# A change to a kernel

A Trainium2 kernel in raw Bass. Each change is traced through the code before it is run; then its result is given, and at the end why.

## The inputs

From the reference program:

~~~python
D_MODEL = 1024
BATCH = 1
SEQ = 256
DEPTH = 1
DEC_BATCH = 8
DEC_SEQ = 1
PAST_LEN = 2048
PAGE_SIZE = 128
GDN_HEADS = 4
GDN_DK = 128
GDN_DV = 128
CONV_WIDTH = 4
GDN_CHUNK = 64
MLA_HEADS = 4
MLA_NOPE = 128
MLA_ROPE = 64
MLA_V = 128
MLA_Q_RANK = 384
MLA_KV_RANK = 256
ROPE_THETA = 10000.0
Q_BLOCK = 128
MLA_SCALE = (MLA_NOPE + MLA_ROPE) ** -0.5
MEM_TOKENS = 256
X_HEADS = 4
X_HEAD_DIM = D_MODEL // X_HEADS
N_EXPERTS = 32
TOP_K = 4
D_FF = D_MODEL
SWIGLU_LIMIT = 7.0
SWIGLU_ALPHA = 1.702
NORM_EPS = 1e-6
GDN_QK_W = GDN_HEADS * GDN_DK
GDN_V_W = GDN_HEADS * GDN_DV
CONV_CH = 2 * GDN_QK_W + GDN_V_W
MLA_OUT_W = MLA_HEADS * MLA_V
MIX_WIDTH = GDN_V_W + MLA_OUT_W
IN_SPLITS = (CONV_CH, GDN_V_W, GDN_HEADS, GDN_HEADS, MLA_Q_RANK, MLA_KV_RANK, MLA_ROPE)
IN_COLS = CONV_CH + GDN_V_W + 2 * GDN_HEADS + MLA_Q_RANK + MLA_KV_RANK + MLA_ROPE
kernel_name = 'hybrid_gdn_mla_xmem_moe_step'
~~~

The reference program's inputs, by name, type and shape:

~~~text
x_prompt: float32 [1, 256, 1024]
x_sample: float32 [8, 1, 1024]
state_gdn: float32 [1, 8, 4, 128, 128]
state_conv: float32 [1, 8, 3, 1536]
cache_latent: float32 [160, 1, 128, 256]
cache_krope: float32 [160, 1, 128, 64]
page_table: int32 [8, 16]
cache_mem_k: float32 [1, 8, 256, 4, 256]
cache_mem_v: float32 [1, 8, 256, 4, 256]
mem_prompt: float32 [1, 256, 1024]
norm_mix: float32 [1, 1024]
w_in: float32 [1, 1024, 2760]
conv_w: float32 [1, 4, 1536]
a_log: float32 [1, 4]
dt_bias: float32 [1, 4]
gdn_norm: float32 [1, 128]
q_norm: float32 [1, 384]
w_uq: float32 [1, 384, 4, 192]
kv_norm: float32 [1, 256]
w_uk: float32 [1, 256, 4, 128]
w_uv: float32 [1, 256, 4, 128]
w_out: float32 [1, 1024, 1024]
norm_x: float32 [1, 1024]
mem_norm: float32 [1, 1024]
w_xq: float32 [1, 1024, 1024]
w_xk: float32 [1, 1024, 1024]
w_xv: float32 [1, 1024, 1024]
w_xo: float32 [1, 1024, 1024]
norm_ffn: float32 [1, 1024]
w_router: float32 [1, 1024, 32]
b_router: float32 [1, 32]
w_e1: float32 [1, 32, 1024, 2048]
b_e1: float32 [1, 32, 2048]
w_e2: float32 [1, 32, 1024, 1024]
b_e2: float32 [1, 32, 1024]
norm_final: float32 [1024]
~~~

## The kernel

This version passes the check below. Parts that the changes do not touch are left out, as marked.

~~~python
from contextlib import ExitStack
import numpy as np
import concourse.bass as bass
from concourse import mybir
F32 = mybir.dt.float32
BF16 = mybir.dt.bfloat16
I32 = mybir.dt.int32
ALU = mybir.AluOpType
ACT = mybir.ActivationFunctionType
AX = mybir.AxisListType.X
P = 128
D = 1024
KD = D // P
SEQ, DEC = 256, 8
TOK = SEQ + DEC
NT = 3
ROWS = (P, P, DEC)
H = 4
CHUNK = 64
CONV = 1536
CB = CONV // P
TAPS = 4
REST = 1224
Z0, B0, A0, CQ0, CKV0, KR0 = 0, 512, 516, 520, 904, 1160
# ... lines 25 to 30 left out
XD = 256
MEM = 256
NE, TOPK = 32, 4
# ... lines 34 to 49 left out
ARENA = 45680
CACHED = (PAST // P) * (KVR + ROPE)
AT_WIN, AT_HEADS, AT_HIST = 0, 22528, 44032
# ... lines 53 to 84 left out
        self.sem, self.n = sem, 0
    def link(self, eng, ins):
        self.n += 1
        ins.then_inc(self.sem, 1)
        eng.wait_ge(self.sem, self.n)
class Arena:
    def __init__(self, tensor, at):
        self.tensor, self.at = tensor, at
    def take(self, shape, dt=F32):
        n = int(np.prod(shape[1:])) * (2 if dt is BF16 else 4) // 4
        ap = self.tensor[0:shape[0], self.at:self.at + n]
        self.at += n
        assert self.at <= self.tensor.shape[1], self.at
        if dt is not F32:
            ap = ap.bitcast(dt)
        if len(shape) > 2:
            names = "abcd"[:len(shape) - 1]
            ap = ap.rearrange(f"p ({' '.join(names)}) -> p {' '.join(names)}", **{k: n for k, n in zip(names, shape[1:])})
        return ap
def rep(ap, shape):
    return ap.unsqueeze(len(ap.shape)).broadcast_to(shape)
# ... lines 106 to 109 left out
def build(nc, x_prompt, x_sample, state_gdn, state_conv, cache_latent, cache_krope, page_table,
# ... lines 111 to 117 left out
    def sem(name, lasting=False):
        s = nc.alloc_semaphore(name)
        if not lasting:
            recent.append(s)
        return s
# ... lines 123 to 132 left out
    arena = keep("arena", [P, ARENA])
    small = keep("small", [P, 64])
    ps = nc.alloc_psum_tensor("ps", [P, 8, 512], F32)
# ... lines 136 to 138 left out
    dve_chain, act_chain, pool_chain = (Chain(sem(n, True)) for n in ("dve_steps", "act_steps", "pool_steps"))
    stored = sem("outputs_stored", True)
    n_stored = [0]
# ... lines 142 to 144 left out
    const_loaded, x_loaded, vec_loaded = sem("const_loaded"), sem("x_loaded", True), sem("vec_loaded")
# ... lines 146 to 178 left out
    def norm_steps(tag, src, tiles, gain_at, ready, ready_at, at, dst=None, kept=None, banks=range(8)):
        squared, varied, rooted, scaled = (sem(f"{tag}_{n}") for n in ("squared", "varied", "rooted", "scaled"))
        turned, emptied = sem(f"{tag}_turned"), sem(f"{tag}_emptied")
# ... lines 182 to 186 left out
        def squares(act):
            act.wait_ge(ready, ready_at)
            for t in tiles:
                act_chain.link(act, nc.scalar.activation(junk[0:ROWS[t], :], src[0:ROWS[t], t, :], ACT.Square,
                                                        accum_out=small[0:ROWS[t], t:t + 1]))
# ... lines 192 to 199 left out
        def scale(dve, i):
            t, place = tiles[i], i % 2 if kept is None else i
# ... lines 202 to 204 left out
        def turn(pe, i):
            r, place = ROWS[tiles[i]], i % 2 if kept is None else i
# ... lines 207 to 222 left out
    def normed_transposed(tag, src, tiles, *rest_of, **named):
        squares, factors, scale, turn, take_out = norm_steps(tag, src, tiles, *rest_of, **named)
# ... lines 225 to 243 left out
    rest = heads.take([P, NT, REST])
    AT_STATES = heads.at
# ... lines 246 to 250 left out
    sig = heads.take([P, CB, TOK])
# ... lines 252 to 360 left out
    AT_SLOTS = 2 * CACHED
    keepers = Arena(arena, AT_STATES)
    st = keepers.take([P, DEC * H, P])
    otok = keepers.take([P, NT, H, P])
# ... lines 365 to 367 left out
    gw = keepers.take([P, 8, NT * H])
# ... lines 369 to 437 left out
    with nc.Block() as block:
# ... lines 439 to 458 left out
        def _(act):
# ... lines 460 to 463 left out
            nc.scalar.copy(small[:, 60:61], small[:, 12:13]).then_inc(ml["squared"], 1)
            act.wait_ge(ml["var"], 1)
            nc.scalar.activation(small[:, 18:24], small[:, 18:24], ACT.Sqrt).then_inc(ml["root"], 1)
            for h in range(H):
                act.wait_ge(ml["proj"], h + 1)
                nc.scalar.copy(qnT[:, h, :], ps[:, h, 0:TOK]).then_inc(ml["proj_moved"], 1)
            for h in range(H):
                act.wait_ge(ml["k_made"], h + 1)
                nc.scalar.copy(knT[:, h, :], ps[:, h, 0:SEQ]).then_inc(ml["k_moved"], 1)
# ... lines 473 to 476 left out
        def _(dve):
# ... lines 478 to 486 left out
            nc.vector.tensor_scalar(small[:, 21:24], small[:, 15:18], 1.0 / KVR, EPS, ALU.mult, ALU.add).then_inc(ml["var"], 1)
            dve.wait_ge(ml["root"], 1)
# ... lines 489 to 498 left out
            nc.vector.tensor_scalar(idx, idxf, float(P // NPAGE), c_(C_SUB, 1), ALU.mult, ALU.add).then_inc(ml["idx"], 1)
            for t in range(NT):
                r = ROWS[t]
                dve.wait_ge(ml["turned"], t + 1)
# ... lines 503 to 519 left out
        def _(pe):
# ... lines 521 to 524 left out
            for t in range(NT):
# ... lines 526 to 531 left out
                pe.transpose(ps[0:ROPE, 2 * t + 1, 2 * P:2 * P + r], kr[0:r, t, :], i).then_inc(ml["turned"], 1)
# ... lines 533 to 560 left out
    ap = {n: sem("att_" + n) for n in ("scored", "max", "exp", "probs", "turned", "pt_ready", "out")}
    with nc.Block() as block:
        @block.tensor
        def _(pe):
# ... lines 565 to 568 left out
            last.then_inc(ap["scored"], 1)
# ... lines 570 to 583 left out
            pe.wait_ge(ap["probs"], 1)
            for h in range(H):
                for j in range(3):
                    last = pe.transpose(ps[:, h, j * P:(j + 1) * P], sc[:, h, j * P:(j + 1) * P], ident)
                last.then_inc(ap["turned"], 1)
# ... lines 589 to 594 left out
        def _(dve):
# ... lines 596 to 602 left out
            dve.wait_ge(ap["scored"], 1)
# ... lines 604 to 615 left out
            dve.wait_ge(ap["exp"], 1)
            link(nc.vector.reciprocal(small[:, 38:46], small[:, 38:46]))
            nc.vector.tensor_tensor(sc[:, :, 0:P], sc[:, :, 0:P], rep(small[:, 38:42], [P, H, P]), ALU.mult)
            nc.vector.tensor_tensor(sc[:, :, P:384], sc[:, :, P:384], rep(small[:, 42:46], [P, H, SEQ]), ALU.mult).then_inc(ap["probs"], 1)
            for h in range(H):
                dve.wait_ge(ap["turned"], h + 1)
# ... lines 622 to 626 left out
        def _(act):
            act.wait_ge(ap["max"], 1)
            for h in range(H):
                for j, (a, b) in enumerate(((0, P), (P, 384))):
                    i = j * H + h
                    act_chain.link(act, nc.scalar.activation(sc[:, h, a:b], sc[:, h, a:b], ACT.Exp, bias=mx[:, i:i + 1], scale=MLA_SCALE,
                                                             accum_out=small[:, 38 + i:39 + i]))
            nc.scalar.copy(small[:, 60:61], small[:, 38:39]).then_inc(ap["exp"], 1)
# ... lines 635 to 640 left out
    sq = Arena(arena, AT_STATES).take([P, 2 * H, TOK])
# ... lines 642 to 648 left out
    with nc.Block() as block:
# ... lines 650 to 659 left out
        def _(act):
            nc.scalar.activation(sq[:, :, :], qkv[:, 0:2 * H, :], ACT.Square).then_inc(g1["squared"], 1)
# ... lines 662 to 667 left out
            nc.scalar.activation(gw[:, 2, :], gw[:, 1, :], ACT.Exp).then_inc(g1["exp"], 1)
            act.wait_ge(g1["plus1"], 1)
            nc.scalar.activation(gw[:, 3, :], gw[:, 2, :], ACT.Ln).then_inc(g1["ln"], 1)
            act.wait_ge(g1["sums"], 1)
            for t in range(2):
                nc.scalar.activation(qTe[:, t].rearrange("p h n -> p (h n)"), ps[:, 1 + t, :], ACT.Exp).then_inc(g1["rows_exp"], 1)
            act.wait_ge(g1["sums_read"], 1)
            nc.scalar.activation(eg[:, :], gsb[:, :], ACT.Exp).then_inc(g1["exp_sums"], 1)
            act.wait_ge(g1["row_min"], 1)
            nc.scalar.activation(decT[:, :, :, :], decT[:, :, :, :], ACT.Exp).then_inc(g1["dec_exp"], 1)
        @block.vector
        def _(dve):
# ... lines 680 to 688 left out
            nc.vector.reciprocal(rk, rk).then_inc(g1["inverted"], 1)
# ... lines 690 to 693 left out
            nc.vector.tensor_tensor(gw[:, 1, :], gw[:, 1, :], gw[:, 0, :], ALU.min).then_inc(g1["neg_abs"], 1)
            dve.wait_ge(g1["exp"], 1)
            nc.vector.tensor_scalar(gw[:, 2, :], gw[:, 2, :], 1.0, None, ALU.add).then_inc(g1["plus1"], 1)
# ... lines 697 to 724 left out
            dve.wait_ge(g1["turned"], 1)
# ... lines 726 to 736 left out
        def _(pe):
# ... lines 738 to 769 left out
            last.then_inc(g1["turned"], 1)
# ... lines 771 to 778 left out
    sa = {n: sem("smla_" + n, True) for n in ("even_turned", "odd_turned", "even_moved", "odd_moved", "scored", "max", "exp",
                                              "p_turned", "pt_moved", "pv_done", "acc_moved")}
    def sampled_pe(pe, k):
# ... lines 782 to 795 left out
        def score():
# ... lines 797 to 799 left out
            if sm_ == 0 and sb > 0:
                pe.wait_ge(sa["exp"], sb)
# ... lines 802 to 808 left out
            last.then_inc(sa["scored"], 1)
# ... lines 810 to 817 left out
        if b > 0 and m == 1:
            pe.wait_ge(sa["exp"], b)
# ... lines 820 to 833 left out
    def sampled_dve(dve, k):
        b, m = k // 4, k % 4
        if b > 0 and m == 1:
            dve.wait_ge(sa["scored"], 4 * b)
            dve_chain.link(dve, nc.vector.tensor_reduce(lmax[:, b - 1:b], ps[:, 7, :], AX, ALU.max))
            nc.vector.tensor_scalar(nmax[:, b - 1:b], lmax[:, b - 1:b], -MLA_SCALE, None, ALU.mult).then_inc(sa["max"], 1)
        for p in range(2 if b < DEC else 0):
            dve.wait_ge(sa["odd_turned"], 2 * k + p + 1)
            if k >= 2:
                dve.wait_ge(sa["scored"], k - 1)
# ... lines 844 to 847 left out
    def sampled_act(act, k):
        b, m = k // 4, k % 4
        def even(p):
            act.wait_ge(sa["even_turned"], 2 * k + p + 1)
            if k >= 2:
                act.wait_ge(sa["scored"], k - 1)
            nc.scalar.copy(KT[:, k % 2, p, 0:3 * P], ps[:, 5, 0:3 * P]).then_inc(sa["even_moved"], 1)
        if b < DEC:
            even(0)
        if b > 0 and m == 1:
# ... lines 858 to 860 left out
            nc.scalar.activation(Pb[:, :], ps[:, 7, :], ACT.Exp, bias=nmax[:, b - 1:b], scale=MLA_SCALE,
                                 accum_out=lsum[:, b - 1:b]).then_inc(sa["exp"], 1)
        if b < DEC:
            even(1)
        if b > 0 and m == 3:
            act.wait_ge(sa["pv_done"], b)
            nc.scalar.copy(acc[:, b - 1, :], ps[:, 4, 0:KVR]).then_inc(sa["acc_moved"], 1)
# ... lines 868 to 891 left out
    with nc.Block() as block:
# ... lines 893 to 922 left out
        def _(act):
            for m in range(1, LEVELS):
                for t in range(2):
# ... lines 926 to 928 left out
                    nc.scalar.copy(Y[:, t], ps[:, t, :].rearrange("p (h n) -> p h n", h=H)).then_inc(y_moved, 1)
# ... lines 930 to 969 left out
    with nc.Block() as block:
# ... lines 971 to 979 left out
        def _(dve):
            for i in range(NC):
# ... lines 982 to 991 left out
                for h in range(H):
# ... lines 993 to 996 left out
                    else:
                        last = nc.vector.scalar_tensor_tensor(S[:, h, :], S[:, h, :], eg[:, a:a + 1], made, ALU.mult, ALU.add)
# ... lines 999 to 1001 left out
            for t in range(2):
                dve.wait_ge(o_made, t + 1)
                dve_chain.link(dve, nc.vector.tensor_copy(otok[:, t], ps[:, t, :].rearrange("p (h n) -> p h n", h=H)))
                rows = slice(CHUNK if t == 0 else 0, P)
                nc.vector.tensor_tensor(otok[rows, t], otok[rows, t], ps[rows, 2 + t, :].rearrange("p (h n) -> p h n", h=H), ALU.add)
        @block.tensor
        def _(pe):
# ... lines 1009 to 1025 left out
                    sampled_pe(pe, k)
            pe.wait_ge(s_ready, NC)
            for t in range(2):
# ... lines 1029 to 1036 stand in the diff
            sp.wait_ge(sm["updated"], H)
# ... lines 1038 to 1043 stand in the diff
        def _(pool):
            for k in range(STEP_HEAD, STEP_REST):
                sampled_pool(pool, k)
        @block.vector
        def _(dve):
            link = lambda ins: dve_chain.link(dve, ins)
            q_s, k_s, v_s = (qkv[:, i * H:(i + 1) * H, SEQ:TOK] for i in range(3))
            egs = eg[:, G_SMP:G_SMP + 32].rearrange("p (h b) -> p h b", h=H)
# ... lines 1052 to 1057 stand in the diff
            link(nc.vector.tensor_tensor(dT[:, :, :], sqk[:, :, :, 1], egs, ALU.mult))
            link(nc.vector.tensor_tensor(dT[:, :, :], v_s, dT[:, :, :], ALU.subtract))
            link(nc.vector.tensor_tensor(dT[:, :, :], dT[:, :, :], bs, ALU.mult))
            link(nc.vector.tensor_tensor(pr[:, :, :], dT[:, :, :], ps[:, 0, 64:96].rearrange("p (h b) -> p h b", h=H), ALU.mult))
            link(nc.vector.tensor_tensor(oT[:, :, :], sqk[:, :, :, 0], egs, ALU.mult))
            nc.vector.tensor_tensor(oT[:, :, :], oT[:, :, :], pr[:, :, :], ALU.add).then_inc(sm["delta"], 1)
            sampled_dve(dve, STEP_HEAD + 1)
            dve.wait_ge(sm["turned"], 1)
            nc.vector.tensor_copy(kts[:, :, :], ps[0:DEC, 1, :].rearrange("p (h n) -> p h n", h=H))
            link(nc.vector.tensor_copy(dts[:, :, :], ps[0:DEC, 2, :].rearrange("p (h n) -> p h n", h=H)))
            nc.vector.tensor_copy(otok[0:DEC, 2], ps[0:DEC, 3, :].rearrange("p (h n) -> p h n", h=H))
            for h in range(H):
                nc.vector.tensor_tensor(delta[:, h], rep1(dts[:, h, :], [DEC, DEC, P]), rep(c_(C_ID, DEC, DEC), [DEC, DEC, P]), ALU.mult).then_inc(sm["blocks"], 1)
            for h in range(H):
                dve.wait_ge(sm["outer"], h + 1)
                for b in range(DEC):
                    s = st[:, b * H + h, :]
                    last = nc.vector.scalar_tensor_tensor(s, s, eg[:, G_SMP + 8 * h + b:G_SMP + 8 * h + b + 1],
                                                          ps[:, 2 * (h % 2) + b // 4, (b % 4) * P:(b % 4 + 1) * P], ALU.mult, ALU.add)
# ... lines 1077 to 1080 left out
        def _(pe):
# ... lines 1082 to 1094 left out
            last.then_inc(sm["turned"], 1)
            sampled_pe(pe, STEP_HEAD + 1)
            for h in range(H):
                pe.wait_ge(sm["blocks"], h + 1)
                if h >= 2:
                    pe.wait_ge(sm["updated"], h - 1)
                for j in range(2):
                    last = pe.matmul(ps[:, 2 * (h % 2) + j, :], kts[:, h, :], delta[:, h, 4 * j:4 * j + 4, :], start=True, stop=True)
# ... lines 1103 to 1109 stand in the diff
    wk, wv, wout, wxq, wxo = (weight(at) for at in (AT_WK, AT_WV, AT_WOUT, AT_WXQ, AT_WXO))
    memt = Arena(arena, AT_MEMT).take([P, 2, D])
# ... lines 1112 to 1119 stand in the diff
            sp.dma_start(wout, w_out[0].rearrange("(k p) n -> p k n", p=P)).then_inc(wout_loaded, 16)
            sp.wait_ge(sa["pv_done"], DEC)
            sp.dma_start(memt, mem_prompt[0].rearrange("(t p) d -> p t d", p=P)).then_inc(mem_loaded, 16)
            sp.dma_start(wk, w_xk[0].rearrange("(k p) n -> p k n", p=P)).then_inc(wkv_loaded, 16)
        @block.gpsimd
        def _(pool):
            for k in range(STEP_REST, STEPS):
# ... lines 1127 to 1133 stand in the diff
                sampled_act(act, k)
# ... lines 1135 to 1146 stand in the diff
            for t in range(NT):
                dve.wait_ge(gn["turned"], t + 1)
                nc.vector.tensor_scalar(yT[:, 0:H, cols(t)], ps[:, t, :].rearrange("p (h n) -> p h n", h=H)[:, :, 0:ROWS[t]],
# ... lines 1150 to 1153 left out
        def _(pe):
            pe.wait_ge(gn["ready"], 1)
            for t in range(NT):
                for h in range(H):
                    r = ROWS[t]
                    last = pe.transpose(ps[:, t, h * P:h * P + r], otok[0:r, t, h, :], c_(C_ID, r, r))
                last.then_inc(gn["turned"], 1)
            for k in range(STEP_REST, STEPS):
                sampled_pe(pe, k)
    jn = {n: sem("join_" + n) for n in ("turned", "max", "exp", "coef", "coef_turned", "ready", "summed", "out_ready", "out")}
    with nc.Block() as block:
        place = Arena(arena, AT_HEADS)
        m8 = place.take([DEC, 4, 32])
        l8 = place.take([DEC, 4, 32])
        own, top, tot, tmp8 = (place.take([DEC, H]) for _ in range(4))
        coef8 = place.take([DEC, 4, 32])
        part = place.take([DEC, 4, H])
        ownm = place.take([DEC, DEC, H])
        csel = place.take([P, DEC, H])
        oLT = place.take([P, 2, DEC, H])
        @block.sync
        def _(sp):
            sp.wait_ge(jn["summed"], 1)
            sp.dma_start(res[:, 0:2, :], x_prompt[0].rearrange("(t p) d -> p t d", p=P)).then_inc(x_loaded, 16)
            sp.dma_start(res[0:DEC, 2, :], x_sample[:, 0, :]).then_inc(x_loaded, 16)
            sp.wait_ge(stored, n_stored[0])
        @block.tensor
        def _(pe):
            pe.transpose(ps[0:DEC, 0, 0:P], lmax, ident)
            pe.transpose(ps[0:DEC, 0, P:2 * P], lsum, ident).then_inc(jn["turned"], 1)
# ... lines 1184 to 1189 left out
            pe.wait_ge(jn["ready"], 1)
# ... lines 1191 to 1201 left out
        def _(act):
            act.wait_ge(jn["max"], 1)
            nc.scalar.activation(part, part, ACT.Exp, scale=MLA_SCALE)
            nc.scalar.activation(own, own, ACT.Exp, scale=MLA_SCALE).then_inc(jn["exp"], 1)
        @block.vector
        def _(dve):
            link = lambda ins: dve_chain.link(dve, ins)
            link(nc.vector.tensor_reduce(own, snew.rearrange("p b h -> p h b"), AX, ALU.add))
            nc.vector.memset(coef8, 0.0)
            dve.wait_ge(jn["turned"], 1)
            nc.vector.tensor_copy(m8.rearrange("p i n -> p (i n)"), ps[0:DEC, 0, 0:P])
            link(nc.vector.tensor_copy(l8.rearrange("p i n -> p (i n)"), ps[0:DEC, 0, P:2 * P]))
            link(nc.vector.tensor_reduce(top, m8[:, :, 0:H].rearrange("p i h -> p h i"), AX, ALU.max))
# ... lines 1215 to 1217 left out
            dve.wait_ge(jn["exp"], 1)
            link(nc.vector.tensor_tensor(l8[:, :, 0:H], l8[:, :, 0:H], part, ALU.mult))
            link(nc.vector.tensor_reduce(tot, l8[:, :, 0:H].rearrange("p i h -> p h i"), AX, ALU.add))
            link(nc.vector.tensor_tensor(tot, tot, own, ALU.add))
            link(nc.vector.reciprocal(tot, tot))
            link(nc.vector.tensor_tensor(own, own, tot, ALU.mult))
            nc.vector.tensor_tensor(coef8[:, :, 0:H], part, rep1(tot, [DEC, 4, H]), ALU.mult)
            nc.vector.tensor_tensor(ownm, rep1(own, [DEC, DEC, H]), rep(c_(C_ID, DEC, DEC), [DEC, DEC, H]), ALU.mult).then_inc(jn["coef"], 1)
            dve.wait_ge(jn["coef_turned"], 1)
            link(nc.vector.tensor_copy(csel, rep(ps[:, 1, 0:DEC], [P, DEC, H])))
            link(nc.vector.tensor_copy(oLT, ps[:, 2, 0:64].rearrange("p (k b h) -> p k b h", k=2, b=DEC)))
            nc.vector.tensor_tensor(csel, csel, rep1(c_(C_HEAD, H), [P, DEC, H]), ALU.mult).then_inc(jn["ready"], 1)
            dve.wait_ge(jn["summed"], 1)
            nc.vector.tensor_tensor(oLT, oLT, ps[:, 3, 0:64].rearrange("p (k b h) -> p k b h", k=2, b=DEC), ALU.add).then_inc(jn["out_ready"], 1)
# ... lines 1232 to 1234 left out
    def add_projection(tag, src, w, loaded, at, beside_sync, beside_vector, beside_vector_1=None, beside_tensor=None, beside_scalar=None):
        made = sem(f"{tag}_made")
        with nc.Block() as block:
            @block.sync
            def _(sp):
                beside_sync(sp)
            @block.scalar
            def _(act):
                if beside_scalar:
                    beside_scalar(act)
# ... lines 1245 to 1251 stand in the diff
                            last = pe.matmul(ps[0:ROWS[t], 2 * t + n, :], src[:, k, cols(t)], w[:, k, n * 512:(n + 1) * 512],
                                             start=(k == 0), stop=(k == KD - 1))
                        last.then_inc(made, 1)
                    if t == 0 and beside_tensor:
                        beside_tensor(pe)
                for k in range(KD):
                    for j in range(4):
                        last = pe.matmul(ps[32 * j:32 * j + DEC, 4, 0:D // 4], src[:, k, cols(2)], w[:, k, j * D // 4:(j + 1) * D // 4],
                                         start=(k == 0), stop=(k == KD - 1), tile_position=(0, 32 * j))
                last.then_inc(made, 1)
# ... lines 1262 to 1267 stand in the diff
                        r = res[0:ROWS[t], t, n * 512:(n + 1) * 512]
                        nc.vector.tensor_tensor(r, r, ps[0:ROWS[t], 2 * t + n, :], ALU.add)
                    if t == 0 and beside_vector_1:
                        beside_vector_1(dve)
                dve.wait_ge(made, 5)
                for j in range(4):
                    r = res[0:DEC, 2, j * D // 4:(j + 1) * D // 4]
                    nc.vector.tensor_tensor(r, r, ps[32 * j:32 * j + DEC, 4, 0:D // 4], ALU.add)
    def load_cross_weights(sp):
        sp.dma_start(wv, w_xv[0].rearrange("(k p) n -> p k n", p=P)).then_inc(wkv_loaded, 16)
        sp.dma_start(wxq, w_xq[0].rearrange("(k p) n -> p k n", p=P)).then_inc(wx_loaded, 16)
    memT = Arena(arena, AT_WXO).take([P, KD, MEM])
    squares, factors, scale, turn, take_out = norm_steps("mem", memt, (0, 1), V_MEM, mem_loaded, 16, AT_WXO + KD * MEM, dst=memT, banks=(5, 6))
    def scale_memory(dve):
        factors(dve)
        scale(dve, 0)
        scale(dve, 1)
# ... lines 1285 to 1290 left out
    add_projection("mix_out", yT, wout, wout_loaded, 16, load_cross_weights, scale_memory, take_out_memory, turn_memory, squares)
    mk = Arena(arena, AT_QX).take([P, 2, D])
    mkT = Arena(arena, AT_MKT).take([P, KD, MEM])
    mv = Arena(arena, AT_MV).take([P, 2, D])
    qxT = Arena(arena, AT_QX).take([P, KD, TOK])
    oxT = xnT
    G = 4
    Kx = Arena(arena, AT_WK).take([P, G, 2, D])
    Vx = Arena(arena, AT_WV).take([P, G, 2, D])
# ... lines 1300 to 1305 stand in the diff
        def _(sp):
            sp.wait_ge(kv_moved, 8)
            store(sp, memk_prompt[0, 0].rearrange("(t p) h n -> p t (h n)", p=P), mk)
            store(sp, memv_prompt[0, 0].rearrange("(t p) h n -> p t (h n)", p=P), mv)
# ... lines 1310 to 1316 stand in the diff
            i = 0
            for w in range(2):
# ... lines 1319 to 1339 left out
        def _(dve):
            factors(dve)
            scale(dve, 0)
            for i in range(8):
# ... lines 1344 to 1346 left out
                if i < NT - 1:
                    scale(dve, i + 1)
# ... lines 1349 to 1355 left out
    ring = [arena[:, at:at + 2048] for at in AT_RING]
# ... lines 1357 to 1369 left out
    after_wxq = Arena(arena, AT_WXQ)
    scx = after_wxq.take([P, 8, MEM])
    pTx = after_wxq.take([P, H, 2, SEQ])
    X_SCALE = XD ** -0.5
    cx = {n: sem("cross_" + n) for n in ("q_made", "q_moved", "scored", "max", "exp", "probs", "turned", "pt_ready", "out", "out_moved")}
    with nc.Block() as block:
        @block.sync
        def _(sp):
            sp.dma_start(wxo, w_xo[0].rearrange("(k p) n -> p k n", p=P)).then_inc(wx_loaded, 16)
            for n in range(2):
                fill(sp, n, 0)
        @block.tensor
        def _(pe):
            pe.wait_ge(wx_loaded, 16)
            for c in range(KD):
                if c >= 4:
                    pe.wait_ge(cx["q_moved"], c - 3)
                for k in range(KD):
                    last = pe.matmul(ps[:, c % 4, 0:TOK], wxq[:, k, c * P:(c + 1) * P], xnT[:, k, :], start=(k == 0), stop=(k == KD - 1))
                last.then_inc(cx["q_made"], 1)
            pe.wait_ge(cx["q_moved"], KD)
            for h in range(H):
# ... lines 1392 to 1400 stand in the diff
                last.then_inc(cx["turned"], 1)
            for k in range(KD):
                pe.wait_ge(cx["pt_ready"], k // 2 + 1)
                if k >= 4:
                    pe.wait_ge(cx["out_moved"], k - 3)
                for s in range(2):
                    last = pe.matmul(ps[:, 4 + k % 4, 0:SEQ], mv[:, s, k * P:(k + 1) * P], pTx[:, k // 2, s, :], start=(s == 0), stop=(s == 1))
# ... lines 1408 to 1430 stand in the diff
            for k in range(KD):
                dve.wait_ge(cx["out"], k + 1)
                nc.vector.tensor_copy(oxT[:, k, 0:SEQ], ps[:, 4 + k % 4, 0:SEQ]).then_inc(cx["out_moved"], 1)
    after_wxq = Arena(arena, AT_WXQ)
    KTx = after_wxq.take([P, 2, KD, MEM])
    qpad = after_wxq.take([P, KD, DEC, 32])
    pS = after_wxq.take([P, MEM])
    pST = after_wxq.take([P, 2, P])
    oS = after_wxq.take([P, D])
    sx = {n: sem("scross_" + n) for n in ("q_ready", "turned", "moved_act", "moved_dve", "scored", "max", "exp", "probs", "p_turned", "pt_ready",
                                          "out", "o_moved", "o_turned", "o_done")}
    with nc.Block() as block:
        @block.sync
        def _(sp):
            for n in (2, 3):
                fill(sp, n, 0)
            for b in range(G):
                sp.wait_ge(sx["scored"], b + 1)
# ... lines 1449 to 1451 left out
            for b in range(G):
                sp.wait_ge(sx["scored"], G + b + 1)
# ... lines 1454 to 1458 left out
        def _(pe):
            pe.wait_ge(sx["q_ready"], 1)
            for g in range(2):
                for b in range(G):
                    n = g * G + b
                    pe.wait_ge(kx_loaded[b], 16 * (g + 1))
                    for s in range(2):
# ... lines 1466 to 1473 left out
                        last.then_inc(sx["turned"], 1)
# ... lines 1475 to 1479 left out
                    last.then_inc(sx["scored"], 1)
                pe.wait_ge(sx["probs"], g + 1)
# ... lines 1482 to 1497 left out
        def _(act):
            for g in range(2):
                for m in range(2 * G * g, 2 * G * (g + 1)):
                    act.wait_ge(sx["turned"], m + 1)
                    n = m // 2
                    if n >= 2:
                        act.wait_ge(sx["scored"], n - 1)
                    nc.scalar.copy(KTx[:, n % 2, 0:4, (m % 2) * P:(m % 2 + 1) * P], ps[:, 2 * (m % 2), :].rearrange("p (k n) -> p k n", k=4)).then_inc(sx["moved_act"], 1)
                act.wait_ge(sx["max"], g + 1)
                nc.scalar.activation(pS[:, :], ps[:, 4, 0:MEM], ACT.Exp, bias=small[:, 46:47], scale=X_SCALE, accum_out=small[:, 47:48]).then_inc(sx["exp"], 1)
                act.wait_ge(sx["out"], g + 1)
                nc.scalar.copy(oS.rearrange("p (a n) -> p a n", a=2), ps[:, 6:8, :]).then_inc(sx["o_moved"], 1)
        @block.vector
        def _(dve):
# ... lines 1512 to 1516 left out
            for g in range(2):
                for m in range(2 * G * g, 2 * G * (g + 1)):
                    dve.wait_ge(sx["turned"], m + 1)
                    n = m // 2
                    if n >= 2:
                        dve.wait_ge(sx["scored"], n - 1)
                    nc.vector.tensor_copy(KTx[:, n % 2, 4:8, (m % 2) * P:(m % 2 + 1) * P], ps[:, 2 * (m % 2) + 1, :].rearrange("p (k n) -> p k n", k=4)).then_inc(sx["moved_dve"], 1)
                dve.wait_ge(sx["scored"], G * (g + 1))
                link(nc.vector.tensor_reduce(small[:, 46:47], ps[:, 4, 0:MEM], AX, ALU.max))
                nc.vector.tensor_scalar(small[:, 46:47], small[:, 46:47], -X_SCALE, None, ALU.mult).then_inc(sx["max"], 1)
                dve.wait_ge(sx["exp"], g + 1)
                link(nc.vector.reciprocal(small[:, 48:49], small[:, 47:48]))
                nc.vector.tensor_scalar(pS[:, :], pS[:, :], small[:, 48:49], None, ALU.mult).then_inc(sx["probs"], 1)
# ... lines 1530 to 1532 left out
                for h in range(H):
                    src = ps[:, 2 + h // 2, :].rearrange("p (k b n) -> p k b n", k=4, b=G)[:, 2 * (h % 2):2 * (h % 2) + 2, :, h]
                    last = nc.vector.tensor_copy(oxT[:, 2 * h:2 * h + 2, SEQ + g * G:SEQ + (g + 1) * G], src)
                last.then_inc(sx["o_done"], 1)
    early_moe = Arena(arena, AT_WXQ)
# ... lines 1538 to 1541 left out
    AT_MOE = early_moe.at
    bias = early_moe.take([NE, 3 * D])
    part = early_moe.take([NE, 3 * D], BF16)
    assert early_moe.at <= AT_WXO
    mo = {n: sem("moe_" + n, n.endswith("loaded")) for n in ("r_loaded", "b_loaded", "pick_loaded", "logits", "top", "exp", "sel", "pos", "rounds")}
    def load_router(sp):
        sp.dma_start(bias[:, 0:2 * D], b_e1[0]).then_inc(mo["b_loaded"], 16)
        sp.dma_start(bias[:, 2 * D:3 * D], b_e2[0]).then_inc(mo["b_loaded"], 16)
# ... lines 1550 to 1552 left out
    def split_biases(dve):
        dve.wait_ge(mo["b_loaded"], 32)
        for i in range(3):
            dve_chain.link(dve, nc.vector.tensor_copy(b1[i * NE:(i + 1) * NE, :], bias[:, :]))
            if i < 2:
                dve_chain.link(dve, nc.vector.tensor_copy(part[:, :], bias[:, :]))
                dve_chain.link(dve, nc.vector.tensor_tensor(bias[:, :], bias[:, :], part[:, :], ALU.subtract))
    add_projection("cross_out", oxT, wxo, wx_loaded, 32, load_router, split_biases)
    late_moe = Arena(arena, AT_MOE)
    xh = late_moe.take([P, NT, D])
    LG = late_moe.take([P, NT, NE + 8])
    LR = late_moe.take([P, NT, NE + 8])
    top = late_moe.take([P, NT, 8])
    sel = late_moe.take([P, NT, NE])
# ... lines 1567 to 1571 left out
    normed_transposed("ffn", res, (0, 1, 2), V_FFN, x_loaded, 64, late_moe.at, kept=xh)
    with nc.Block() as block:
# ... lines 1574 to 1590 left out
        def _(act):
            act.wait_ge(mo["top"], NT)
            for t in range(NT):
                r = ROWS[t]
                last = nc.scalar.activation(gate[0:r, t, :], LG[0:r, t, 0:NE], ACT.Exp, bias=cnt[0:r, t:t + 1])
            last.then_inc(mo["exp"], 1)
        @block.vector
        def _(dve):
# ... lines 1599 to 1613 left out
            dve.wait_ge(mo["exp"], 1)
# ... lines 1615 to 1634 left out
    PAIRS = NE // 2
# ... lines 1636 to 1644 left out
    lp = {n: sem("pair_" + n) for n in ("picked", "gathered", "xe_ready", "gt_turned", "gt_ready", "glu", "clipped", "joined", "sig", "act", "a_turned",
# ... lines 1646 to 1655 left out
    with nc.Block() as block:
# ... lines 1657 to 1760 left out
        def _(act):
            def pair(it):
                act.wait_ge(lp["gt_turned"], it + 1)
                nc.scalar.copy(gT[:, 0:2, :], ps[:, 4, 0:2 * P].rearrange("p (t n) -> p t n", t=2))
                nc.scalar.copy(gT[:, 2, 0:DEC], ps[:, 4, 2 * P:2 * P + DEC]).then_inc(lp["gt_ready"], 1)
                act.wait_ge(lp["glu"], it + 1)
                nc.scalar.activation(sg[:, :], glu[:, :], ACT.Sigmoid, scale=1.702).then_inc(lp["sig"], 1)
                act.wait_ge(lp["a_turned"], it + 1)
                nc.scalar.copy(aT[:, 0:4, :].rearrange("p k n -> p (k n)"), ps[:, 6, :]).then_inc(lp["a_act"], 1)
                wait_y(act, it)
                nc.scalar.copy(ye[:, 0:512], ps[:, 4, :]).then_inc(lp["y_act"], 1)
# ... lines 1772 to 1775 left out
        def _(dve):
            def tables(done):
                for x in range(2):
                    for t in range(NT):
                        q = ROWS[t]
                        io = c_(C_IOTA, SLOTS, q)
                        if type(done) is int:
                            place, mine = slice(x, x + 1), slice(x, x + 1)
                        else:
                            place, mine = bass.ds(done * 2 + x, 1), bass.ds((done % PAIRS) * 2 + x, 1)
# ... lines 1786 to 1794 left out
            def activation(it):
                wait_hidden(dve, it)
                hid = ps[:, 0:4, :].rearrange("p c (n j) -> p c n j", j=2)
                nc.vector.tensor_scalar(glu[:, :].rearrange("p (c n) -> p c n", c=4), hid[:, :, :, 0], 7.0, None, ALU.min).then_inc(lp["glu"], 1)
                nc.vector.tensor_scalar(lin[:, :].rearrange("p (c n) -> p c n", c=4), hid[:, :, :, 1], 7.0, -7.0, ALU.min, ALU.max).then_inc(lp["clipped"], 1)
                dve.wait_ge(lp["clipped"], it + 1)
                nc.vector.scalar_tensor_tensor(lin[:, :], lin[:, :], 1.0, glu[:, :], ALU.add, ALU.mult).then_inc(lp["joined"], 1)
                dve.wait_ge(lp["joined"], it + 1)
                dve.wait_ge(lp["sig"], it + 1)
                nc.vector.tensor_tensor(lin[:, :], lin[:, :], sg[:, :], ALU.mult).then_inc(lp["act"], 1)
            def add_outputs(it):
# ... lines 1806 to 1809 left out
                for t in range(NT):
                    for c in range(2):
# ... lines 1812 to 1814 left out
                        nc.vector.tensor_tensor(a, a, ps[0:ROWS[t], COMBINE_BANKS[i], :], ALU.add).then_inc(lp["added"], 1)
# ... lines 1816 to 1829 left out
    fn = {n: sem("final_" + n) for n in ("gain", "sq", "var", "root", "done")}
    with nc.Block() as block:
        place = Arena(arena, AT_MOE)
        nf, junk = place.take([P, D]), place.take([P, D])
        @block.sync
        def _(sp):
# ... lines 1836 to 1842 left out
            sp.wait_ge(stored, n_stored[0])
        @block.scalar
        def _(act):
            for t in range(NT):
                act_chain.link(act, nc.scalar.activation(junk[0:ROWS[t], :], res[0:ROWS[t], t, :], ACT.Square, accum_out=small[0:ROWS[t], t:t + 1]))
            nc.scalar.copy(small[:, 3:4], small[:, 3:4]).then_inc(fn["sq"], 1)
            act.wait_ge(fn["var"], 1)
            nc.scalar.activation(small[:, 4:7], small[:, 4:7], ACT.Sqrt).then_inc(fn["root"], 1)
        @block.vector
        def _(dve):
            dve.wait_ge(fn["sq"], 1)
            nc.vector.tensor_scalar(small[:, 4:7], small[:, 0:3], 1.0 / D, EPS, ALU.mult, ALU.add).then_inc(fn["var"], 1)
            dve.wait_ge(fn["root"], 1)
# ... lines 1856 to 1879 left out
~~~

## The check

Each version is built for the chip and then run in the instruction-level simulator with its race detector on. The run must end, and the outputs must be finite and agree with the reference within bounds. A version can fail by a data race, a semaphore race, a deadlock, NaN or inf, wrong values, a read of memory that it has not written, or a refusal by the build. The simulator fills memory that was never written with NaN and refuses most reads of bytes that still belong to an earlier tile.

## Change 1, to the kernel above

~~~diff
--- before.py
+++ after.py
@@ -1029,8 +1029,21 @@
                 for h in range(H):
                     last = pe.matmul(ps[:, t, h * P:(h + 1) * P], iT[:, t, h, :], vnew[:, t, h, :], start=True, stop=True)
                 last.then_inc(o_made, 1)
+    gn = {n: sem("gnorm_" + n) for n in ("sig", "var", "root", "ready", "turned")}
+    def gate_and_squares(dve, tiles, osq, sig):
+        link = lambda ins: dve_chain.link(dve, ins)
+        a, n = tiles[0], len(tiles)
+        o = otok[:, a:a + n].rearrange("p t h n -> p (t h) n")
+        z = rest[:, a:a + n, Z0:Z0 + H * P]
+        link(nc.vector.tensor_tensor(osq, o, o, ALU.mult))
+        link(nc.vector.tensor_reduce(gw[:, 0, H * a:H * (a + n)], osq, AX, ALU.add))
+        dve.wait_ge(gn["sig"], 1 + (a > 0))
+        link(nc.vector.tensor_tensor(sig, sig, z, ALU.mult))
+        link(nc.vector.tensor_tensor(o, o, sig.rearrange("p t (h n) -> p (t h) n", n=P), ALU.mult))
     sm = {n: sem("smp_" + n) for n in ("prod", "seen", "delta", "turned", "blocks", "outer", "updated", "o_ready", "moved")}
     with nc.Block() as block:
+        place = Arena(arena, AT_SLOTS)
+        osq01, sig01 = place.take([P, 2 * H, P]), place.take([P, 2, H * P])
         @block.sync
         def _(sp):
             store(sp, gdn_prompt[0, 0].rearrange("h k v -> k h v"), S[:, :, :])
@@ -1038,6 +1051,7 @@
             store(sp, gdn_sample[0].rearrange("b h k v -> k (b h) v"), st[:, :, :])
         @block.scalar
         def _(act):
+            nc.scalar.activation(sig01, rest[:, 0:2, Z0:Z0 + H * P], ACT.Sigmoid).then_inc(gn["sig"], 1)
             for k in range(STEP_HEAD, STEP_REST):
                 sampled_act(act, k)
         @block.gpsimd
@@ -1052,6 +1066,7 @@
             bs = gsb[:, G_BSMP:G_BSMP + 32].rearrange("p (h b) -> p h b", h=H)
             nc.vector.memset(otok[:, 2], 0.0)
             nc.vector.tensor_tensor(pr[:, :, :], q_s, k_s, ALU.mult).then_inc(sm["prod"], 1)
+            gate_and_squares(dve, (0, 1), osq01, sig01)
             sampled_dve(dve, STEP_HEAD)
             dve.wait_ge(sm["seen"], 1)
             sqk = ps[:, 0, 0:64].rearrange("p (h b j) -> p h b j", h=H, j=2)
@@ -1103,7 +1118,6 @@
                 last.then_inc(sm["outer"], 1)
                 for k in head_steps(h):
                     sampled_pe(pe, k)
-    gn = {n: sem("gnorm_" + n) for n in ("sig", "sq", "var", "root", "ready", "turned")}
     AT_WK, AT_MEMT, AT_MV, AT_WOUT, AT_WV, AT_WXQ, AT_WXO = 0, 8192, 10240, 12288, 20480, 28672, 36864
     AT_QX, AT_MKT = AT_WOUT + 3 * D, AT_WOUT + 3 * D + KD * TOK
     weight = lambda at: Arena(arena, at).take([P, KD, D])
@@ -1112,8 +1126,7 @@
     mem_loaded, wkv_loaded, wout_loaded, wx_loaded = (sem(n, True) for n in ("mem_loaded", "wkv_loaded", "wout_loaded", "wx_loaded"))
     with nc.Block() as block:
         place = Arena(arena, AT_HEADS)
-        osq = place.take([P, NT * H, P])
-        sig = place.take([P, NT, H * P])
+        osq, sig = place.take([P, H, P]), place.take([P, 1, H * P])
         o3 = otok[:, :, :, :].rearrange("p t h n -> p (t h) n")
         @block.sync
         def _(sp):
@@ -1127,7 +1140,7 @@
                 sampled_pool(pool, k)
         @block.scalar
         def _(act):
-            nc.scalar.activation(sig[:, :, :], rest[:, :, Z0:Z0 + H * P], ACT.Sigmoid).then_inc(gn["sig"], 1)
+            nc.scalar.activation(sig, rest[:, 2:3, Z0:Z0 + H * P], ACT.Sigmoid).then_inc(gn["sig"], 1)
             act.wait_ge(gn["var"], 1)
             nc.scalar.activation(gw[:, 1, :], gw[:, 1, :], ACT.Sqrt).then_inc(gn["root"], 1)
             for k in range(STEP_REST, STEPS):
@@ -1135,12 +1148,8 @@
         @block.vector
         def _(dve):
             link = lambda ins: dve_chain.link(dve, ins)
-            link(nc.vector.tensor_tensor(osq, o3, o3, ALU.mult))
-            link(nc.vector.tensor_reduce(gw[:, 0, :], osq, AX, ALU.add))
+            gate_and_squares(dve, (2,), osq, sig)
             nc.vector.tensor_scalar(gw[:, 1, :], gw[:, 0, :], 1.0 / P, EPS, ALU.mult, ALU.add).then_inc(gn["var"], 1)
-            dve.wait_ge(gn["sig"], 1)
-            link(nc.vector.tensor_tensor(sig[:, :, :], sig[:, :, :], rest[:, :, Z0:Z0 + H * P], ALU.mult))
-            link(nc.vector.tensor_tensor(o3, o3, sig[:, :, :].rearrange("p t (h n) -> p (t h) n", n=P), ALU.mult))
             dve.wait_ge(gn["root"], 1)
             link(nc.vector.reciprocal(gw[:, 1, :], gw[:, 1, :]))
             nc.vector.tensor_tensor(o3, o3, rep(gw[:, 1, :], [P, NT * H, P]), ALU.mult).then_inc(gn["ready"], 1)
@@ -1245,7 +1254,6 @@
             @block.tensor
             def _(pe):
                 pe.wait_ge(loaded, at)
-                pe.wait_ge(x_loaded, 64)
                 for t in range(2):
                     for n in range(2):
                         for k in range(KD):
@@ -1262,6 +1270,7 @@
             @block.vector
             def _(dve):
                 beside_vector(dve)
+                dve.wait_ge(x_loaded, 64)
                 for t in range(2):
                     for n in range(2):
                         dve.wait_ge(made, 2 * t + n + 1)
@@ -1300,6 +1309,7 @@
     kx_loaded = [sem(f"xkey{b}_loaded") for b in range(G)]
     vx_loaded = sem("xvalue_loaded")
     squares, factors, scale, turn, take_out = norm_steps("x", res, (0, 1, 2), V_X, x_loaded, 64, AT_WOUT, banks=(6, 7))
+    keys_stored = [0]
     kv_made, kv_moved, mk_turned = sem("kv_made"), sem("kv_moved"), sem("mk_turned")
     with nc.Block() as block:
         @block.sync
@@ -1310,7 +1320,7 @@
             for b in range(G):
                 sp.dma_start(Kx[:, b], cache_mem_k[0, b].rearrange("(s p) h n -> p s (h n)", p=P)).then_inc(kx_loaded[b], 16)
             sp.dma_start(Vx, cache_mem_v[0, 0:G].rearrange("b (s p) h n -> p b s (h n)", p=P)).then_inc(vx_loaded, 16)
-            sp.wait_ge(stored, n_stored[0])
+            keys_stored[0] = n_stored[0]
         @block.tensor
         def _(pe):
             pe.wait_ge(wkv_loaded, 32)
@@ -1392,9 +1402,9 @@
                 for q in range(2):
                     for k in range(2):
                         last = pe.matmul(ps[:, 4 + h, q * MEM:(q + 1) * MEM], qxT[:, 2 * h + k, q * P:(q + 1) * P], mkT[:, 2 * h + k, :], start=(k == 0), stop=(k == 1))
-            last.then_inc(cx["scored"], 1)
-            pe.wait_ge(cx["probs"], 1)
-            for h in range(H):
+                last.then_inc(cx["scored"], 1)
+            for h in range(H):
+                pe.wait_ge(cx["probs"], h + 1)
                 for q in range(2):
                     for s in range(2):
                         last = pe.transpose(ps[:, h, s * SEQ + q * P:s * SEQ + (q + 1) * P], scx[:, 2 * h + q, s * P:(s + 1) * P], ident)
@@ -1408,23 +1418,32 @@
                 last.then_inc(cx["out"], 1)
         @block.scalar
         def _(act):
+            act.wait_ge(stored, keys_stored[0])
             for c in range(KD):
                 act.wait_ge(cx["q_made"], c + 1)
                 nc.scalar.copy(qxT[:, c, :], ps[:, c % 4, 0:TOK]).then_inc(cx["q_moved"], 1)
-            act.wait_ge(cx["max"], 1)
-            for i in range(8):
-                act_chain.link(act, nc.scalar.activation(scx[:, i, :], ps[:, 4 + i // 2, (i % 2) * MEM:(i % 2 + 1) * MEM], ACT.Exp,
-                                                         bias=small[:, 30 + i:31 + i], scale=X_SCALE, accum_out=small[:, 38 + i:39 + i]))
-            nc.scalar.copy(small[:, 60:61], small[:, 38:39]).then_inc(cx["exp"], 1)
+            for h in range(H):
+                act.wait_ge(cx["max"], h + 1)
+                for i in (2 * h, 2 * h + 1):
+                    last = nc.scalar.activation(scx[:, i, :], ps[:, 4 + h, (i % 2) * MEM:(i % 2 + 1) * MEM], ACT.Exp,
+                                                bias=small[:, 30 + i:31 + i], scale=X_SCALE, accum_out=small[:, 38 + i:39 + i])
+                last.then_inc(cx["exp"], 1)
         @block.vector
         def _(dve):
             link = lambda ins: dve_chain.link(dve, ins)
-            dve.wait_ge(cx["scored"], 1)
-            link(nc.vector.tensor_reduce(small[:, 30:38], ps[:, 4:8, :].rearrange("p h (q n) -> p (h q) n", q=2), AX, ALU.max))
-            nc.vector.tensor_scalar(small[:, 30:38], small[:, 30:38], -X_SCALE, None, ALU.mult).then_inc(cx["max"], 1)
-            dve.wait_ge(cx["exp"], 1)
-            link(nc.vector.reciprocal(small[:, 38:46], small[:, 38:46]))
-            nc.vector.tensor_tensor(scx, scx, rep(small[:, 38:46], [P, 8, MEM]), ALU.mult).then_inc(cx["probs"], 1)
+            def negative_max(h):
+                dve.wait_ge(cx["scored"], h + 1)
+                m = small[:, 30 + 2 * h:32 + 2 * h]
+                link(nc.vector.tensor_reduce(m, ps[:, 4 + h, :].rearrange("p (q n) -> p q n", q=2), AX, ALU.max))
+                nc.vector.tensor_scalar(m, m, -X_SCALE, None, ALU.mult).then_inc(cx["max"], 1)
+            negative_max(0)
+            for h in range(H):
+                if h + 1 < H:
+                    negative_max(h + 1)
+                dve.wait_ge(cx["exp"], h + 1)
+                total = small[:, 38 + 2 * h:40 + 2 * h]
+                link(nc.vector.reciprocal(total, total))
+                nc.vector.tensor_tensor(scx[:, 2 * h:2 * h + 2, :], scx[:, 2 * h:2 * h + 2, :], rep(total, [P, 2, MEM]), ALU.mult).then_inc(cx["probs"], 1)
             for h in range(H):
                 dve.wait_ge(cx["turned"], h + 1)
                 nc.vector.tensor_copy(pTx[:, h, :, :].rearrange("p s n -> p (s n)"), ps[:, h, :]).then_inc(cx["pt_ready"], 1)
~~~

### Trace

1. Hunks in order.
 - `gn` loses "sq" and is allocated before `sm`; `gate_and_squares` is new (otok, gw row 0, `gn["sig"]`).
 - The `sm` block adds `osq01`, `sig01` at `AT_SLOTS`, a Sigmoid on ACT and a gate call on DVE.
 - The old `gn` line goes. In the gn block, `osq` and `sig` shrink to one tile, Sigmoid takes tile 2, and the DVE gate call takes tile 2.
 - `add_projection`: the `x_loaded` wait moves from PE to DVE.
 - The key block drops `sp.wait_ge(stored, ...)` and records `keys_stored`. ACT of the cross block waits for it.
 - Cross block: `scored`, `probs`, `max` and `exp` become per head, over banks 4 to 7, `small` 30:46 and `scx`.

2. Can the `gn` semaphores be recycled between the two blocks? `sem` without `lasting` appends to `recent`, and whatever empties that list is left out. The printed lines from the last `sampled_pe(pe, k)` of the sm block, through `AT_WK`, `weight`, `wk`, `memt`, `mem_loaded`, to the next `with nc.Block()` contain no release call. `gn["sig"]` therefore carries 1 out of the first block and reaches 2 in the second. The number of live semaphores falls by one.

3. Waits on `gn["sig"]`: for tiles (0, 1), `1 + (a > 0)` is 1; for (2,) it is 2. Both increments come from ACT Sigmoids, one per block. In the sm block the Sigmoid is ACT's first instruction, with no wait before it, so DVE cannot be stuck behind `sampled_act`. The value 2 cannot be met early.

4. Shapes for a=0, n=2: `o` is [P,8,128], `osq01` is [P,8,128], the reduce target `gw[:, 0, 0:8]` is [P,8], `z` is [P,2,512], and `sig01` is [P,2,512] regrouped to [P,8,128]. For a=2, n=1: [P,4,128], `gw[:, 0, 8:12]`, `rest[:, 2:3, 0:512]`. All are fp32 SBUF operands, legal on DVE and ACT.

5. Is otok complete when squared? Its last writer, the unlinked add `otok[rows, t]`, ends DVE's part of the preceding block. The Trainium skill's Vector page says a same-engine read after write is not safe merely from program order. Here a block boundary lies between. The same kind of boundary carries the unlinked `res` adds of `add_projection` to later readers, so the kernel depends on that boundary as a completion point. In addition, the memset and the `prod` multiply run first. `memset(otok[:, 2])` is disjoint from tiles 0 and 1.

6. Inside the helper every DVE step is linked: square, reduce, gate, product. The in-place product on `o` follows the square's completion, so sums are of ungated values as before. `gw[:, 0, 0:8]` is kept until `gw[:, 1, :]` is formed in the gn block; printed users of gw are the g1 block and this norm. The tile-2 square happens after the sampled copy into `otok[0:DEC, 2]` in the earlier block. The result `o3 * rep(gw)` covers all 12 groups after both gates.

7. Bytes of `osq01` and `sig01`: `CACHED` = 16·320 = 5120, given widths 256 and 64 and 2048 past tokens, so `AT_SLOTS` = 10240. Two takes of 1024 give 10240 to 12288, which is precisely memt's span and ends at `AT_WOUT`. The span of `2 * CACHED` from 0 ends at 10240. Does anything alive in the sm block lie there: S being stored, `delta`, `kts`, `qkv`, `eg`, or sampled buffers? Those allocations are in left-out lines.
 Partial evidence: memt is loaded there only after `pv_done`, which could mean that sampled data use it, or only that wk beside it needs the wait. Long-lived `acc`, `lmax`, `lsum` cannot be there, since memt lands before the join block reads them. This point stays open.

8. New `osq` and `sig` in the gn block use 22528 to 23552, inside the former 22528 to 25600. No growth.

9. `x_loaded` wait: PE's matmuls read `src` and `w` only. DVE is the one that touches `res`, and its wait of 64 stands after `beside_vector(dve)` and before the first `tensor_tensor(r, r, ps...)`. `scale_memory` uses memory rows and `split_biases` uses biases; neither printed body uses `res`. The value 64 is all the loads, so no partial DMA count is accepted.

10. Store wait: the DMA out of `mk` (15360 to 17408) may now be in flight past the block. The next writer there is `qxT` at `AT_QX`, written only by ACT's copies, which follow `act.wait_ge(stored, keys_stored[0])`. `keys_stored[0]` is set after both `store` calls, so the total covers both. `mv` is only read by PE in the cross block. The sync queue's new writes are wxo at 36864 and up, and `fill` into the ring, whose addresses are unseen; that block's two fills cannot cover mv or qxT, which that block still uses. Later blocks come after ACT's wait.

11. Could PE block on ACT's store wait? PE fills four banks for c = 0..3, then waits `q_moved`; ACT proceeds once the DMAs land. No cycle.

12. Cross loop, h=0: PE scores into bank 4 and increments `scored` to 1. DVE reduces bank 4, linked, scales `small[30:32]`, `max`=1. ACT then reads bank 4 while DVE reduces bank 5 and PE writes later banks. DVE's bank 4 read is complete through the link, so no two engines meet in a bank. `exp`=1 lets DVE invert `small[38:40]` and scale `scx[0:2]`, `probs`=1.
 h=2: `negative_max(3)` precedes the wait for `exp` 3, which ACT can give from `max` 3. h=3: no further maximum, `probs`=4. No deadlock.

13. ACT issues two activations per head and increments only on the second. Is the first covered? The engine queue is strict FIFO by the skill's PSUM page, and the router block uses the same multi-activation form with `last.then_inc(mo["exp"], 1)`; completion of the earlier one is what the kernel takes from it. Their outputs and accumulator columns are disjoint. `sx["exp"]` increments directly on an activation with `accum_out`, so dropping the copy to column 60 loses nothing.

14. `scx` overlays wxq at 28672. ACT's first write to it follows `max` 1, which follows `scored` 1, issued after all q matmuls; PE's matmuls complete in program order. PE transposes head h into bank h, whose q copies are over by `q_moved` 8. The output matmuls into banks 4 to 7 need `pt_ready` 1, and DVE reaches that only after all four `exp` waits, so every score bank has been read.

15. Weighing: per-head pipeline, moved waits and semaphore lifetimes close on printed lines. The riskiest new access is `osq01`/`sig01` at 10240 to 12288 in the sm block; only its exact fit between the end of `2 * CACHED` and `AT_WOUT` supports it, and no printed line names another tenant in that block. If it failed, a data race or corrupted operand would appear there first. The forecast is a pass; the riskiest access whose closing line is printed is the overwrite of mk by qxT, closed by `act.wait_ge(stored, keys_stored[0])`.

Verdict before the run: it passes the check (chance of passing: 76 in 100).

### Result

The version failed with a semaphore race.

~~~text
SemaphoreRace: PE (I-4010) waits for semaphore $175 wx_loaded >= 16, which can be met by SP (I-3655) (incremented it to 16) and also by SP (I-4004) (incremented it to 32): on hardware the wait may pass after either.
~~~

## Trying a fix

PE's I-4010 is `pe.wait_ge(wx_loaded, 16)` in the cross block. SP's I-3655 is the `wxq` load in `load_cross_weights` (0 to 16), and SP's I-4004 the `wxo` load (16 to 32). The change replaced `sp.wait_ge(stored, n_stored[0])` by `keys_stored[0] = n_stored[0]`. SP had waited there for stores queued after `wxq`, whose completion likely ordered that load too. Now SP issues `wxo` without having waited for `wxq`, and ACT's wait on `stored` does not hold SP. Increments of both loads can mix to reach 16 with `wxq` incomplete. SP must see `wx_loaded` at 16 before it issues `wxo`. Raising PE's wait to 32 would make the queries wait for `wxo`; restoring the store wait would undo the change's purpose.

~~~diff
--- before.py
+++ after.py
@@ -1386,4 +1386,5 @@
         @block.sync
         def _(sp):
+            sp.wait_ge(wx_loaded, 16)
             sp.dma_start(wxo, w_xo[0].rearrange("(k p) n -> p k n", p=P)).then_inc(wx_loaded, 16)
             for n in range(2):
~~~

The `wxo` increment now follows SP's own wait, and so follows the `wxq` increments that PE's wait for 16 counts; both waits are then unambiguous. The final count stays 32 for `cross_out`. The `wxq` load was issued two blocks of work earlier and needs nothing from the cross block, so no deadlock arises. What remains is a fault hidden behind this one: `fill` writes ring addresses in left-out lines without the old store wait, and the cross block's per-head pipeline has yet to run. Chance of passing: 83 in 100.

The patched version passed the check.

The run confirms that the race on `wx_loaded` is gone and that the check finds no second fault behind it; the patched version was not run on a chip. The patch cures the fault: `wxo` is issued after SP's own wait for the first 16. It gives up the overlap of the `wxo` load, and of the `fill` calls behind it, with an unfinished `wxq` load. That the stores had likely ordered `wxq` was a guess at left-out lines. Restoring the store wait would have taken back only the move of that wait, not the change's whole purpose.

## Why change 1 failed

An increment that a wait does not count is safe if it is ordered after that wait, or after the increments that the wait counts. Before the change the second held, likely through the completed stores: the Trainium skill's DMA page says that a semaphore increment lands after every earlier write of that SDMA engine. On a chip, PE could read part of wxq before it lands (not run).

The trace in hindsight. Step 10 went wrong. It examined the removed store wait for reuse of mk and mv, and passed "the sync queue's new writes are wxo at 36864 and up" by address alone. The printed `.then_inc(wx_loaded, 16)` on both loads, beside PE's wait for 16 and cross_out's 32, showed a shared counter whose first load no SP wait now covered.

Step 15's claim that moved waits close is therefore false.

Step 7 called 10240 to 12288 "precisely memt's span". `AT_MEMT` is 8192, so memt spans 8192 to 10240, and the span named is that of `mv`. Nor does memt need to land before the join block reads: it is issued before then, and `mem_loaded` is waited on later. The open question about `osq01` and `sig01` names no proven fault, and the patched version keeps those lines and passes.

To carry over. When a wait is removed from a DMA-issuing queue or moved to another engine, list every later DMA on that queue and its semaphore, not only its addresses. If an earlier DMA increments the same semaphore and a partial count is waited on, find what still orders the later increment after that wait, or after the increments that the wait counts. Either order is enough.
